# A change to a kernel

A Trainium2 kernel in raw Bass. Each change is traced through the code before it is run; then its result is given, and at the end why.

## The inputs

From the reference program:

~~~python
D_MODEL = 1024
BATCH = 1
SEQ = 256
DEPTH = 2
CHUNK = 64
N_MIXERS = 2
N_ATTN_LAYERS = (DEPTH + 1) // 2
N_REC_LAYERS = DEPTH // 2
N_HEADS = 16
HEAD_DIM = D_MODEL // N_HEADS
LEFT_CHUNKS = 8
BAND_CHUNKS = LEFT_CHUNKS + 1
BAND = BAND_CHUNKS * CHUNK
MAX_REL_DIST = 128
N_REL = 2 * MAX_REL_DIST + 1
NEG_INF = -1e30
D_RNN = D_MODEL
N_RG_BLOCKS = 8
RG_BLOCK = D_RNN // N_RG_BLOCKS
CONV_WIDTH = 4
RG_C = 8.0
D_FF = 4 * D_MODEL
RMS_EPS = 1e-6
DEPTH_2 = 1
HEAD_DIM_2 = 64
ATTN_WIDTH = D_MODEL // 2
N_ATTN_HEADS = ATTN_WIDTH // HEAD_DIM_2
N_KV_HEADS = 2
KV_WIDTH = N_KV_HEADS * HEAD_DIM_2
WINDOW = 128
BLOCK = 128
ROPE_THETA = 500000.0
ROTARY_DIM = HEAD_DIM_2 // 4
POOL_WINDOWS = (2, 4, 8, 16)
N_POOL_GROUPS = len(POOL_WINDOWS)
POOL_WIDTH = D_MODEL // 2
POOL_GROUP_WIDTH = POOL_WIDTH // N_POOL_GROUPS
MIX_WIDTH = ATTN_WIDTH + POOL_WIDTH
IN_WIDTH = ATTN_WIDTH + 2 * KV_WIDTH + POOL_WIDTH
D_FF_2 = 2816
EPS = 1e-6
_drawn_inputs = setup_inputs
def setup_inputs(seed=0):
    out = dict(first_inputs(seed))
    for name, value in second_inputs(seed + 1).items():
        if name != "x":
            out[name + "_2"] = value
    return out
def setup_inputs(seed=0):
    import zlib
    import numpy as np
    out = dict(_drawn_inputs(seed))
    spreads = {}
    factors = {'rec_b_ga': 28.226,
     'rec_b_gx': 8.0,
     'rec_b_o': 4.418,
     'sink_logits_2': 30.501,
     'ffn2_norm_2': 3.067}
    for name, (base, spread) in spreads.items():
        noise = np.random.default_rng([zlib.crc32(name.encode()), seed]).standard_normal(out[name].shape)
        drawn = base * np.exp(spread * noise) if base else spread * noise
        out[name] = jnp.asarray(drawn.astype(out[name].dtype))
    for name, factor in factors.items():
        out[name] = (out[name] * factor).astype(out[name].dtype)
    return out
~~~

## The kernel

This version passes the check below. Parts that the changes do not touch are left out, as marked.

~~~python
from contextlib import ExitStack, contextmanager
import numpy as np
import concourse.bass as bass
from concourse import mybir
F32 = mybir.dt.float32
F32R = mybir.dt.float32r
BF16 = mybir.dt.bfloat16
ACT = mybir.ActivationFunctionType
ALU = mybir.AluOpType
P = 128
S = 256
T = S // P
D = 1024
KB = D // P
EPS = 1e-6
HD = 64
QSCALE = HD ** -0.5
N_HEADS, CHUNK, MAX_REL = 16, 64, 128
CONV = 4
D_FF, D_FF_2 = 4096, 2816
HEADS_2, KV_2, WINDOW, ROT, THETA = 8, 2, 128, 16, 500000.0
POOL_WINDOWS = (2, 4, 8, 16)
PG = len(POOL_WINDOWS)
NEG = -1e30
PIECE = 2048
RING = 3
RAW = 6
LOOK = RING - 1
BODY = 6
VECTORS = [("norm_mix0", 8), ("norm_mlp0", 8), ("norm_mix1", 8), ("norm_mlp1", 8), ("norm_final", 8),
# ... lines 31 to 33 left out
    def __init__(self, count):
        self.count, self.reg = count, None
class Step:
    def __init__(self, c, loop=None, per=0):
        self.c, self.loop, self.per = c, loop, per
    def of(self, mult=1, plus=0):
        return Step(self.c * mult + plus, self.loop, self.per * mult)
    def value(self):
        return self.c if self.loop is None else self.loop.reg * self.per + self.c
    def slot(self, n):
        assert self.loop is None or self.per % n == 0
        return self.c % n
def as_step(x):
    return x if isinstance(x, Step) else Step(x)
class Series:
    def __init__(self, nc, name, unit=1):
        self.sem, self.unit, self.claimed = nc.alloc_semaphore(name), unit, 0
    def claim(self, n):
        self.claimed += n
        return self.claimed - n
class Plan:
    def __init__(self, nc, engines):
        self.queues = {e: [] for e in engines}
        self.done = {e: Series(nc, f"{e}_done") for e in engines}
        self.named, self.loop_now = {}, None
    def op(self, engine, emit, after=(), name=None, signal=None):
        if name:
            assert signal is None and self.loop_now is None and name not in self.named, name
            signal = self.done[engine]
            self.named[name] = (signal, Step(signal.claim(1)))
        self.queues[engine].append((emit, list(after), signal))
    @contextmanager
    def loop(self, count):
        self.loop_now = loop = Loop(count)
        outer, self.queues = self.queues, {e: [] for e in self.queues}
        yield loop
        for e, body in self.queues.items():
            if body:
                outer[e].append((loop, body, None))
        self.queues, self.loop_now = outer, None
    def write(self, engine, e):
        self._write(e, self.queues[engine], {})
    def _write(self, e, entries, met):
        for emit, after, signal in entries:
# ... lines 78 to 97 left out
def steps(plan, first, count, per, body, straight=0):
    turns = (count - straight) // per
    if turns > 1:
        with plan.loop(turns) as loop:
            for k in range(per):
                body(Step(first + k, loop, per))
    else:
        turns = 0
    for k in range(first + turns * per, first + count):
        body(Step(k))
def bcast(ap, *dims):
    return bass.AP(tensor=ap.tensor, offset=ap.offset, ap=[list(ap.ap[0])] + [list(d) for d in dims])
def build(nc, A, out):
    plan = Plan(nc, ("sp", "act", "dve", "pool", "pe"))
    op = plan.op
    def sb(name, shape, dt=F32):
        return nc.alloc_sbuf_tensor(name, shape, dt)[tuple(slice(None) for _ in shape)]
# ... lines 115 to 134 left out
    work = nc.alloc_sbuf_tensor("work", [P, work_bytes // 4], F32)
    bank = [nc.alloc_psum_tensor(f"bank{i}", [P, 512], F32)[:, :] for i in range(8)]
    acc = [[bank[0], bank[1]], [bank[2], bank[3]]]
    RMS_BANK = bank[7]
    def at(kib, *shape):
        n, o = int(np.prod(shape)), int(kib * 256)
        assert (o + n) * 4 <= work_bytes, (kib, shape)
        v = work[:, o:o + n]
        if len(shape) == 1:
            return v
        names = "abcd"[:len(shape)]
        return v.rearrange(f"p ({' '.join(names)}) -> p {' '.join(names)}", **dict(zip(names, shape)))
    def r32(ap):
        return ap.bitcast(F32)
# ... lines 149 to 151 left out
    def col(name, k):
        return cols[:, col_at[name] + k:col_at[name] + k + 1]
    def gain(name):
        return cols[:, col_at[name]:col_at[name] + KB]
    landed = [Series(nc, f"landed{i}", 16) for i in range(RAW)]
# ... lines 157 to 164 left out
    acc_done = Series(nc, "acc_done")
    turned = Series(nc, "turned")
# ... lines 167 to 172 left out
    def load(name, dst, src, engine="pool", after=()):
        const_in[name] = Series(nc, f"in_{name}", 16)
        op(engine, lambda e: e.dma_start(dst, src), after=after, signal=const_in[name])
    def has(name):
        return (const_in[name], 0)
    class Stream:
        n = 0
    def u_src(w, cstep):
        v = w.rearrange("(k p) c -> p k c", p=P)
        return lambda: v[:, :, bass.ds(cstep.value(), 2 * P)]
    def d_src(w, rstep):
        return lambda: w[bass.ds(rstep.value(), 2 * P), :].rearrange("(k p) c -> p k c", p=P)
    def load_piece(n, src, kind):
        n, slot = as_step(n), as_step(n).slot(RAW)
        dst = raw[slot].rearrange("p (k c) -> p k c", k=KB if kind == "U" else 2)
        op("sp", lambda e: e.dma_start(dst, src()), after=[(lo_done, n.of(1, -RAW))] if free(n, RAW) else [],
           signal=landed[slot])
    def free(n, ring):
        return n.loop is not None or n.c >= ring
    def split_hi(n):
        n = as_step(n)
        s, r = n.slot(RING), n.slot(RAW)
        after = [(landed[r], Step(n.c // RAW, n.loop, n.per // RAW))]
        if free(n, RING):
            after.append((used, n.of(1, -RING)))
        op("act", lambda e: e.activation(w_hi[s], raw[r], ACT.Copy), after=after, signal=hi_done)
    def split_lo(n):
        n = as_step(n)
        s, r = n.slot(RING), n.slot(RAW)
        op("dve", lambda e: e.tensor_tensor(w_lo[s], raw[r], r32(w_hi[s]), ALU.subtract),
           after=[(hi_done, n)], signal=lo_done)
    def split_piece(n):
        if as_step(n).loop is not None or as_step(n).c < TOTAL:
            split_hi(n), split_lo(n)
    def split_now(n):
        return [(hi_done, n), (lo_done, n)]
    def u_piece(n, dst, after=(), after_k=None, between=None, freed=None):
# ... lines 210 to 212 left out
        def block(k):
            def emit(e):
                for b in range(2):
                    o = dst[:, b * S:(b + 1) * S]
                    for i, (w, x) in enumerate(((whi, xT_hi), (whi, xT_lo), (wlo, xT_hi))):
                        last = e.matmul(o, w[:, k, b * P:(b + 1) * P], x[:, k, :],
                                        start=(k == 0 and b == 0 and i == 0), stop=(k == KB - 1 and i == 2),
                                        skip_group_check=True)
                return last
            return emit
        for k in range(KB):
            op("pe", block(k), after=(list(after) + split_now(n) if k == 0 else []) + (after_k(k) if after_k else []),
               signal=used if k == KB - 1 else None, name=f"{freed}{k}" if freed and k < KB - 1 else None)
            if after_k and turn_later:
# ... lines 227 to 233 left out
        def emit(e):
            for kk in kks:
                xhi, xlo = lhs(kk, t)
                for x, ws in ((xhi, (whi, wlo)), (xlo, (whi,))):
                    for w in ws:
                        for half in halves:
                            mm = e.matmul(acc[t][half], x, w[:, kk, half * 512:(half + 1) * 512],
                                          start=(first and kk == 0 and x is xhi and w is whi),
                                          stop=(last and kk == 1 and x is xlo), skip_group_check=True)
            return mm
        op("pe", emit, after=after, signal=signal)
    def d_piece(n, lhs, first=False, after=()):
        n = as_step(n)
        for t in range(T):
            d_part(n, lhs, t, (0, 1), (0, 1), first, after=list(after) + split_now(n) if t == 0 else (),
                   signal=used if t == T - 1 else None)
    def last_d_pieces(one, two):
        (n1, lhs1, after1), (n2, lhs2, after2) = one, two
        c = acc_done.claim(2)
        d_part(n1, lhs1, 0, (0, 1), (0, 1), after=list(after1) + split_now(n1))
        d_part(n2, lhs2, 0, (0, 1), (0, 1), last=True, after=list(after2) + split_now(n2), signal=acc_done)
        closing.extend([
            lambda: d_part(n1, lhs1, 1, (0,), (0, 1)),
            lambda: d_part(n1, lhs1, 1, (1,), (0, 1), signal=used),
            lambda: d_part(n2, lhs2, 1, (0, 1), (0,), last=True, signal=acc_done),
            lambda: d_part(n2, lhs2, 1, (0,), (1,)),
            lambda: d_part(n2, lhs2, 1, (1,), (1,), last=True, signal=used)])
        return [[(acc_done, c)] * 2, [(acc_done, c + 1), (used, n2)]]
    closing, split_later = [], []
    def close(n=5):
        for part in closing[:n]:
            part()
        del closing[:n]
    vec_rows = at(0, 2, P)
    VEC_ROWS = [P, ncols - P]
    vec_in = [Series(nc, f"vec_in{g}", 16) for g in range(2)]
    for g, n in enumerate(VEC_ROWS):
        op("act", lambda e, g=g, n=n: e.dma_start(vec_rows[0:n, g, :], A["vectors"][g * P:g * P + n, :]),
           signal=vec_in[g])
    x_in = [Series(nc, f"x_in{t}", 16) for t in range(T)]
    for t in range(T):
        op("sp", lambda e, t=t: e.dma_start(h[:, t, :], A["x"][t * P:(t + 1) * P, :]), signal=x_in[t])
    op("pool", lambda e: e.memset(ident, 0.0), name="ident0")
    op("pool", lambda e: e.affine_select(out=ident, in_=ident, compare_op=ALU.not_equal, fill=1.0, base=0,
                                         pattern=[[-1, P]], channel_multiplier=1), after=["ident0"], name="ident")
    op("pool", lambda e: e.memset(ones, 1.0), name="ones")
    op("pool", lambda e: e.memset(minus_half, -0.5), name="minus_half")
    op("pool", lambda e: e.memset(zeros, 0.0), name="zeros")
    op("act", lambda e: e.activation(tiny[:, 0, 0:1], ones[:, 0:1], ACT.Copy), after=["ones"])
    def turn_vectors(g):
        rows = VEC_ROWS[g]
        return lambda e: e.transpose(bank[0][:, g * P:g * P + rows], vec_rows[0:rows, g, :], ident[0:rows, 0:rows])
    for g in range(2):
        op("pe", turn_vectors(g), after=["ident", (vec_in[g], 0)], name=f"vec_turn{g}")
    op("dve", lambda e: e.tensor_copy(cols, bank[0][:, 0:ncols]), after=["vec_turn1"], name="cols")
    norms, turn_later, QS = [], [], 4
    def turn_h(name, gains, acc0=None, scale=1.0, between=None, x_at=4,
               turn_banks=(5, 6, 7, 0)):
        j = len(norms)
        norms.append(name)
        base = turned.claim(QS * T)
        assert x_full.claim(QS * T) == xhi_done.claim(QS * T) == base == QS * T * j
        assert xlo_done[0].claim(QS) == xlo_done[1].claim(QS) == QS * j
        full = at(x_at, QS, 2 * P)
        banks = [bank[i] for i in turn_banks]
        def add(t, q):
            if acc0 is not None:
                op("dve", lambda e: e.scalar_tensor_tensor(
                    out=h[:, t, q * 2 * P:(q + 1) * 2 * P], in0=acc[t][q // 2][:, (q % 2) * 2 * P:(q % 2 + 1) * 2 * P],
                    scalar=scale, in1=h[:, t, q * 2 * P:(q + 1) * 2 * P], op0=ALU.mult, op1=ALU.add),
                    after=[acc0[t][q // 2]], name=f"{name}_h{t}{q}")
        def turn(t, q):
            def emit(e):
                for i in range(2):
                    k = 2 * q + i
                    tr = e.transpose(banks[q][:, i * P:(i + 1) * P], h[:, t, k * P:(k + 1) * P], ident)
                return tr
            have = [f"{name}_h{t}{q}"] if acc0 is not None else [(x_in[t], 0)]
            op("pe", emit, after=have + ["ident"] + ([(x_full, base + q)] if t else []), signal=turned)
        def gained(t, q):
            op("dve", lambda e: e.tensor_tensor(
                full[:, q, :].rearrange("p (k s) -> p k s", k=2),
                banks[q][:, 0:2 * P].rearrange("p (k s) -> p k s", k=2),
                bcast(gains[:, q * 2:q * 2 + 2], [1, 2], [0, P]), ALU.mult),
                after=[(turned, base + QS * t + q), "cols"] + ([(xlo_done[0], QS * j + q)] if t else []),
                signal=x_full)
        def halves(t, q):
            i = base + QS * t + q
            src = full[:, q, :].rearrange("p (k s) -> p k s", k=2)
            hi, lo = (x[:, q * 2:q * 2 + 2, t * P:(t + 1) * P] for x in (xT_hi, xT_lo))
            op("act", lambda e: e.activation(hi, src, ACT.Copy), after=[(x_full, i)], signal=xhi_done)
            op("dve" if t else "pool", lambda e: e.tensor_tensor(lo, src, r32(hi), ALU.subtract),
               after=[(xhi_done, i)], signal=xlo_done[t])
        junk = at(0, D)
        def square(t):
            have = [f"{name}_h{t}3"] if acc0 is not None else [(x_in[t], 0)]
            op("act", lambda e, t=t: e.activation(junk, h[:, t, :], ACT.Square, accum_out=ssq[:, t:t + 1]),
               after=have + ([f"{name}_ss0"] if t else ["cols"]), name=f"{name}_ss{t}")
        for t in range(T):
            add(t, 0)
            for q in range(QS + 1):
                if q + 1 < QS:
                    add(t, q + 1)
                if q < QS:
                    gained(t, q)
                if q:
# ... lines 340 to 346 left out
        square(0), square(1)
        if acc0 is None:
            for t in range(T):
                for q in range(QS):
                    turn(t, q)
        else:
# ... lines 353 to 359 left out
            turn(1, 1)
            turn_later.extend([lambda q=q: turn(1, q) for q in range(2, QS)])
        for t in range(T):
            make_rstd(f"{name}_r{t}", t, f"{name}_ss{t}")
            last = f"{name}_r{t}"
            if between is not None:
                op("dve", lambda e, t=t: e.scalar_tensor_tensor(
                    out=h[:, t, :], in0=h[:, t, :], scalar=rstd[:, t:t + 1], in1=between, op0=ALU.mult,
                    op1=ALU.mult),
                   after=[last, f"{name}_ss{t}", (turned, base + QS * t + QS - 1), has("norm_final")],
                   name=f"{name}_n{t}")
                op("act", lambda e, t=t: e.activation(junk, h[:, t, :], ACT.Square,
# ... lines 372 to 380 left out
    def make_rstd(name, i, ss):
        v = rstd[:, i:i + 1]
        op("pool", lambda e: e.tensor_scalar(v, ssq[:, i:i + 1], 1.0 / D, EPS, ALU.mult, ALU.add), after=[ss],
           name=f"{name}_v")
        op("pool", lambda e: e.tensor_tensor(v, v, minus_half, ALU.pow), after=[f"{name}_v", "minus_half"],
           name=name)
    def spread_rms(name):
        for t in range(T):
            op("pe", lambda e, t=t: e.matmul(RMS_BANK[:, t * P:(t + 1) * P], ones[:, 0:P], diag[:, t, :],
                                             start=True, stop=True),
               after=[f"{name}_diag{t}", "ones", (xlo_done[1], QS * len(norms) - 1)], name=f"{name}_spread{t}")
        op("dve", lambda e: e.tensor_copy(rms, RMS_BANK[:, 0:S]), after=[f"{name}_spread{T - 1}"],
           name=f"{name}_rms")
    def x_block_ready(j):
        return lambda k: [(xlo_done[t], QS * (j - 1) + k // 2) for t in range(T)]
    def rms_pair():
        return bcast(rms, [0, 2], [1, S])
    def pair(ap):
        return ap.rearrange("p (b s) -> p b s", b=2)
    def feed_forward(name, ups, down, width, straight=0):
        pairs, nu = width // (2 * P), len(ups)
        each, n0, bufs = nu + 1, Stream.n, (3 if nu == 1 else 2)
        b_zt, b_zf = z_t.claim(pairs), z_f.claim(pairs)
        b_zg = z_g.claim(pairs) if nu == 2 else 0
        b_hi, b_lo = zhi_done.claim(pairs), zlo_done.claim(pairs)
        j = len(norms)
        tmp = [at(0, 2 * S), at(2, 2 * S), at(4, 2 * S)]
        def ups_at(p):
            return Step(n0) if p.loop is None and p.c == 0 else p.of(each, n0 - 1)
        def d_at(p):
            return p.of(each, n0 + each - 1) if p.loop is None and p.c == pairs - 1 \
                else p.of(each, n0 + 2 * each - 2)
        def psum_of(p, i):
            return bank[4 + p.slot(bufs) * nu + i]
        def up(p):
            n = ups_at(p)
            for i, w in enumerate(ups):
                load_piece(n.of(1, i), u_src(w, p.of(2 * P)), "U")
            for i in range(nu):
                after = []
                if free(p, bufs):
                    after = [(z_t, p.of(1, b_zt - bufs))]
                first = p.loop is None and p.c == 0 and i == 0
                u_piece(n.of(1, i), psum_of(p, i), after=after, after_k=x_block_ready(j) if first else None)
        def down_of(p):
            n = d_at(p)
            load_piece(n, d_src(down, p.of(2 * P)), "D")
            s = p.slot(bufs)
            return n, lambda kk, t: (z_hi[:, s, kk * S + t * P:kk * S + (t + 1) * P],
                                     z_lo[:, s, kk * S + t * P:kk * S + (t + 1) * P]), \
                [(zhi_done, p.of(1, b_hi)), (zlo_done, p.of(1, b_lo))]
# ... lines 432 to 465 left out
        def turn(p):
            up(p)
            n, lhs, after = down_of(p.of(1, -1))
            d_piece(n, lhs, after=after)
            n = ups_at(p)
            for i in range(each - 1):
                split_piece(n.of(1, i + LOOK))
            finish_z(p)
            split_piece(n.of(1, each - 1 + LOOK))
# ... lines 475 to 487 left out
    def project(name, w, order, ready):
        n0, pieces = Stream.n, []
        for m, i in enumerate(order):
            load_piece(n0 + m, d_src(w, Step(i * 2 * P)), "D")
            pieces.append((Step(n0 + m), lambda kk, t, i=i: (xT_hi[:, 2 * i + kk, t * P:(t + 1) * P],
                                                             xT_lo[:, 2 * i + kk, t * P:(t + 1) * P]), ready(i)))
            if m < len(order) - 2:
                d_piece(*pieces[m][:2], first=(m == 0), after=pieces[m][2])
            if m < len(order) - 1:
                split_piece(n0 + m + LOOK)
        split_later.append(n0 + len(order) - 1 + LOOK)
        Stream.n += len(order)
        return last_d_pieces(*pieces[-2:])
    def attention(name, pairs, widths, masks, qT, kT, v, o, pt, pp, ready, sinks=False, stage_mask=None):
        A_ = {k: Series(nc, f"{name}_{k}") for k in
# ... lines 503 to 508 left out
        def prev(series, j, n=1, plus=0):
            return [(series, j.of(n, plus))] if j.loop is not None or j.c * n + plus >= 0 else []
        def split_qk(j):
            for i, (x, xh, xl) in enumerate(((qT, q_hi, q_lo), (kT, k_hi, k_lo))):
                op("act", lambda e, x=x, xh=xh: e.activation(xh, x[:, bass.ds(j.value(), 1), :].squeeze(1)
                                                             if j.loop else x[:, j.c, :], ACT.Copy),
                   after=prev(A_["s"], j, 2, -1) + ready, signal=A_["qkhi"])
                op("dve", lambda e, x=x, xh=xh, xl=xl: e.tensor_tensor(
                    xl, x[:, bass.ds(j.value(), 1), :].squeeze(1) if j.loop else x[:, j.c, :], r32(xh),
                    ALU.subtract), after=[(A_["qkhi"], j.of(2, i))], signal=A_["qklo"])
        def scores(j):
            for hd in range(2):
                r = slice(hd * HD, (hd + 1) * HD)
                def emit(e, r=r, hd=hd):
                    for t in range(T):
                        dst = bank[4 + hd][:, off[t]:off[t] + widths[t]]
                        for i, (q_, k_) in enumerate(((q_hi, k_hi), (q_hi, k_lo), (q_lo, k_hi))):
                            mm = e.matmul(dst, q_[r, t * P:(t + 1) * P], k_[r, 0:widths[t]], start=(i == 0),
                                          stop=(i == 2))
                    return mm
                op("pe", emit, after=[(A_["qklo"], j.of(2, 1))] + prev(A_["tm"], j, 4, 2 * hd - 3),
                   signal=A_["s"])
# ... lines 531 to 544 left out
                def sink_of(e):
                    s_ = sink[:, bass.ds(j.of(2, hd).value(), 1)] if j.loop else sink[:, j.c * 2 + hd:j.c * 2 + hd + 1]
                    return s_
# ... lines 548 to 555 left out
        def exps(j, hd):
            for t in range(T):
                sl = slice(off[t], off[t] + widths[t])
                c = 2 * hd + t
                op("act", lambda e, sl=sl, c=c: e.activation(pp[hd][:, sl], pp[hd][:, sl], ACT.Exp,
                                                             bias=nm[:, c:c + 1], accum_out=sm[:, c:c + 1]),
                   after=[(A_["nm"], j.of(2, hd))], signal=A_["ex"] if t == T - 1 else None)
            if sinks and hd == 1:
                op("act", lambda e: e.activation(es, sd, ACT.Exp), after=[(A_["sd"], j.of(4, 3))],
                   signal=A_["es"])
        def turn_weights(j):
            for hd in range(2):
                def emit(e, hd=hd):
                    for i, (t, kt) in enumerate(tiles):
                        a = off[t] + kt * P
                        tr = e.transpose(bank[6 + hd][:, i * P:(i + 1) * P], pp[hd][:, a:a + P], ident)
                    return tr
                op("pe", emit, after=[(A_["ex"], j.of(2, hd))] + prev(A_[f"pt{hd}"], j, 1, -1),
                   signal=A_["tr"])
        def copy_turned(j, hd):
            n = len(tiles) * P
            after = [(A_["tr"], j.of(2, hd))] + prev(A_["pv"], j, 1, -1)
            if hd:
                op("act", lambda e: e.activation(pt[hd][:, 0:n], bank[6 + hd][:, 0:n], ACT.Copy), after=after,
                   signal=A_["pt1"])
            else:
                op("dve", lambda e: e.tensor_copy(pt[hd][:, 0:n], bank[6 + hd][:, 0:n]), after=after,
                   signal=A_["pt0"])
        def apply_weights(j):
            def emit(e):
                for hd in range(2):
                    for t in range(T):
                        mine = [(i, kt) for i, (tt, kt) in enumerate(tiles) if tt == t]
                        for m, (i, kt) in enumerate(mine):
                            src = v[:, kt, bass.ds(j.of(P).value(), P)] if j.loop else \
                                v[:, kt, j.c * P:(j.c + 1) * P]
                            mm = e.matmul(bank[0][:, (2 * hd + t) * P:(2 * hd + t + 1) * P],
                                          pt[hd][:, i * P:(i + 1) * P], src, start=(m == 0),
                                          stop=(m == len(mine) - 1))
                return mm
            op("pe", emit, after=[(A_["pt0"], j), (A_["pt1"], j)] + prev(A_["o"], j, 1, -1) + ready,
               signal=A_["pv"])
        def recips(j):
            done = [(A_["ex"], j.of(2, 1))]
            if sinks:
                op("dve", lambda e: e.tensor_tensor(sm, sm, es, ALU.add), after=done + [(A_["es"], j)],
                   signal=A_["sa"])
                done = [(A_["sa"], j)]
            op("dve", lambda e: e.reciprocal(rc, sm), after=done + prev(A_["o"], j, 1, -1), signal=A_["rc"])
        def store_o(j):
            def emit(e):
                dst = o[:, bass.ds(j.value(), 1), :, :].squeeze(1) if j.loop else o[:, j.c, :, :]
                return e.tensor_tensor(dst.rearrange("p t (h d) -> p h t d", h=2),
                                       bass.AP(tensor=bank[0].tensor, offset=bank[0].offset,
                                               ap=[list(bank[0].ap[0]), [2 * P + HD, 2], [P, 2], [1, HD]]),
                                       bcast(rc, [2, 2], [1, 2], [0, HD]), ALU.mult)
            op("dve", emit, after=[(A_["pv"], j), (A_["rc"], j), (A_["qklo"], j.of(2, 1))], signal=A_["o"])
# ... lines 613 to 615 left out
        def side(j):
            if stage_mask:
                op("pool", lambda e: stage_mask(e, j), after=prev(A_["tm"], j, 4, -1) + ready, signal=A_["msk"])
            if sinks:
                op("pool", lambda e: e.tensor_copy(sink_pair, sink[:, bass.ds(j.of(2).value(), 2)] if j.loop
                                                   else sink[:, 2 * j.c:2 * j.c + 2]),
                   after=prev(A_["sd"], j, 4, -1) + [has("sink")], signal=A_["sx"])
        def turn(j, more):
            side(j)
            scores(j)
            before = j.of(1, -1)
            have_before = j.loop is not None or j.c > 0
            if have_before:
                recips(before)
                turn_weights(before)
            if more:
                split_qk_act(j.of(1, 1))
            if have_before:
                copy_turned(before, 1)
            mask_and_max(j, 0)
            exps(j, 0)
            if have_before:
                copy_turned(before, 0)
            mask_and_max(j, 1)
            exps(j, 1)
            if more:
                split_qk_dve(j.of(1, 1))
            if have_before:
                apply_weights(before)
                store_o(before)
        def split_qk_act(j):
            q = plan.queues["dve"]
            k = len(q)
            split_qk(j)
            held.extend(q[k:])
            del q[k:]
        def split_qk_dve(j):
            plan.queues["dve"].extend(held)
            held.clear()
# ... lines 655 to 670 left out
            def emit(e, m=m, dst=dst):
                for i in range(4):
                    tr = e.transpose(dst[:, i * P:(i + 1) * P], o[:, 2 * m + i // 2, i % 2, :], ident)
                return tr
# ... lines 675 to 684 left out
    TOTAL = 4 + 8 + 4 + 2 * (D_FF // 256) + 8 + 4 + 2 * (D_FF // 256) + 3 * (D_FF_2 // 256) + 5 + 4 \
        + 3 * (D_FF_2 // 256)
    for n in range(LOOK):
        split_piece(n)
    turn_h("L0", gain("norm_mix0"), x_at=40, turn_banks=(5, 6, 7, 4))
    ER, FAR = 384, 2 * MAX_REL
    table, er = at(2, FAR + 1), at(4, ER)
    load("rel", table[0:N_HEADS, :], A["rel"], engine="pool")
    op("dve", lambda e: e.tensor_copy(er[0:N_HEADS, 0:FAR], table[0:N_HEADS, 1:FAR + 1]), after=[has("rel")],
       name="er_near")
    op("dve", lambda e: e.tensor_copy(er[0:N_HEADS, FAR:ER], bcast(table[0:N_HEADS, FAR:FAR + 1], [0, ER - FAR])),
       name="er_far")
    er_dram = nc.dram_tensor("er_scratch", [N_HEADS, ER], F32, kind="Internal").ap()
# ... lines 698 to 700 left out
    load("bias", falling, bass.AP(tensor=er_dram.tensor, offset=0, ap=[[1, P], [ER, N_HEADS], [1, S]]), engine="pool",
         after=[(er_out, 0)])
    op("pool", lambda e: e.tensor_copy(bias, falling[:, :, ::-1]), after=[has("bias")], name="bias_rising")
    op("pool", lambda e: e.memset(bias[0:CHUNK, :, S - CHUNK:], NEG), after=["bias_rising"], name="bias")
    load("gate_a", gate_w[:, 0], A["w_ga"].rearrange("n c e -> c n e"), engine="pool")
# ... lines 706 to 714 left out
    def small(fn, extra_after=()):
        prior = [chain[-1]] if chain else ["cols"]
        chain.append(f"sp{len(chain)}")
        op("dve", fn, after=prior + list(extra_after), name=chain[-1])
    small(lambda e: e.tensor_scalar(sp[0], a_, -1.0, None, ALU.mult))
    small(lambda e: e.tensor_tensor(sp[1], a_, sp[0], ALU.min))
    op("act", lambda e: e.activation(sp[2], sp[1], ACT.Exp), after=[chain[-1]], name="sp_exp")
    small(lambda e: e.tensor_scalar(sp[3], sp[2], 2.0, None, ALU.add), ["sp_exp"])
    small(lambda e: e.reciprocal(sp[4], sp[3]))
    small(lambda e: e.tensor_tensor(sp[3], sp[2], sp[4], ALU.mult))
    small(lambda e: e.tensor_tensor(sp[4], sp[3], sp[3], ALU.mult))
    TERMS = 9
    small(lambda e: e.tensor_scalar(sp[5], sp[4], 1.0 / (2 * TERMS + 1), 1.0 / (2 * TERMS - 1), ALU.mult, ALU.add))
    for m in range(TERMS - 2, -1, -1):
        small(lambda e: e.tensor_tensor(sp[5], sp[5], sp[4], ALU.mult))
        small(lambda e, m=m: e.tensor_scalar(sp[5], sp[5], 1.0 / (2 * m + 1), None, ALU.add))
    small(lambda e: e.tensor_tensor(sp[5], sp[5], sp[3], ALU.mult))
    small(lambda e: e.tensor_scalar(sp[0], sp[0], 0.0, None, ALU.max))
    small(lambda e: e.scalar_tensor_tensor(out=sp[5], in0=sp[5], scalar=2.0, in1=sp[0], op0=ALU.mult, op1=ALU.add))
    small(lambda e: e.tensor_scalar(spp, sp[5], 8.0, None, ALU.mult))
    small(lambda e: e.tensor_scalar(spn, sp[5], -8.0, None, ALU.mult))
    small(lambda e: e.tensor_tensor(gg, cols[:, col_at["norm_final"]:col_at["norm_final"] + KB],
                                    cols[:, col_at["ffn1_norm"]:col_at["ffn1_norm"] + KB], ALU.mult))
    def vec(name, i=0):
        return cols[:, col_at[name] + i * KB:col_at[name] + (i + 1) * KB]
    small(lambda e: e.tensor_tensor(conv_bias, vec("conv_w"), vec("conv_w", 1), ALU.add))
    for tap in range(2, CONV):
        small(lambda e, tap=tap: e.tensor_tensor(conv_bias, conv_bias, vec("conv_w", tap), ALU.add))
    small(lambda e: e.tensor_tensor(conv_bias, conv_bias, vec("b_in"), ALU.mult))
    small(lambda e: e.tensor_tensor(conv_bias, conv_bias, vec("conv_b"), ALU.add))
    w_qkv = A["w_qkv"]
    qT, kT, v = at(24, KB, S), at(32, KB, S), None
    j0 = len(norms)
    acc0 = project("v", w_qkv[:, 2 * D:3 * D], range(4),
                   lambda i: [(xlo_done[t], QS * (j0 - 1) + i) for t in range(T)])
    close()
    v = vbuf = sb("v", [P, T, D])
    for t in range(T):
        for half in range(2):
            op("act", lambda e, t=t, half=half: e.activation(v[:, t, half * 512:(half + 1) * 512], acc[t][half],
                                                             ACT.Copy, scale=rstd[:, t:t + 1]),
               after=[acc0[t][half], f"L0_r{t}"], name=f"v{t}{half}")
    split_piece(split_later.pop())
    spread_rms("L0")
# ... lines 759 to 764 left out
        to = (qT if p < 4 else kT)[:, 2 * (p % 4):2 * (p % 4) + 2, :]
        op("dve", lambda e, to=to, dst=dst, p=p: e.scalar_tensor_tensor(
            out=to, in0=pair(dst), scalar=QSCALE if p < 4 else 1.0, in1=rms_pair(), op0=ALU.mult, op1=ALU.mult),
           after=[(used, n0 + p), "L0_rms"] + ([chain[-1], "bias_rising"] if p == 0 else []), signal=z_t)
    Stream.n += 8
    stage = sb("stage", [P, 2, S])
    def stage_bias(e, j):
        src = bias[:, bass.ds(j.of(2).value(), 2), :] if j.loop else bias[:, 2 * j.c:2 * j.c + 2, :]
        return e.tensor_copy(stage, src)
    pp = [at(0, 384), at(1.5, 384)]
    pt = [at(3, 384), at(4.5, 384)]
    mb = attention("a1", KB, [P, S], lambda hd, t: stage[:, hd, S - [P, S][t]:], qT, kT, v,
                   o=qT.rearrange("p j (t c) -> p j t c", t=T), pt=pt, pp=pp,
                   ready=[(z_t, b_zt + 7), "v11", "bias", "L0_ss1"],
                   stage_mask=stage_bias)
    a0 = project("wo", A["w_o"], range(4), lambda i: [(mix_lo, mb + i)])
    turn_h("M0", gain("norm_mlp0"), a0)
    a0 = feed_forward("M0", [A["w1"][0]], A["w2"][0], D_FF)
    turn_h("L1", gain("norm_mix1"), a0)
    BP = S + CONV - 1
    xb, xc, rr, nt = at(4, KB, BP), at(13, KB, S), at(21, KB, S), at(29, KB, S)
    ig, sq = [at(37 + i, S) for i in range(2)], [at(39 + i, S) for i in range(2)]
    bo = at(41, D)
    load("b_o", bo, bass.AP(tensor=A["b_o"].tensor, offset=A["b_o"].offset, ap=[[0, P], [1, D]]), after=["L1_h13"])
    for t in range(T):
        op("pool", lambda e, t=t: e.tensor_tensor(h[:, t, :], h[:, t, :], bo, ALU.add),
           after=[has("b_o"), (turned, QS * T * len(norms) - 1), f"L1_ss{t}"], name=f"h_bo{t}")
    op("dve", lambda e: e.tensor_scalar(xb[:, :, 0:CONV - 1],
                                        bcast(cols[:, col_at["b_in"]:col_at["b_in"] + 1], [1, KB], [0, CONV - 1]),
                                        -1.0, None, ALU.mult),
       after=["L1_ss1", (xlo_done[1], QS * len(norms) - 1)], name="conv_pad")
    w_in = A["w_in"]
    n0, b_zt, j1 = Stream.n, z_t.claim(8), len(norms)
    def x_pair(p):
        op("dve", lambda e: e.tensor_tensor(xb[:, 2 * p:2 * p + 2, CONV - 1:], pair(bank[4 + p % 3]), rms_pair(),
                                            ALU.mult), after=[(used, n0 + p), "L1_rms", "L1_ss1"], signal=z_t)
    def conv(p):
        for n in (2 * p, 2 * p + 1):
            op("pool", lambda e, n=n: e.tensor_scalar(xc[:, n, :], xb[:, n, 0:S], col("conv_w", n),
                                                      conv_bias[:, n:n + 1], ALU.mult, ALU.add),
               after=[(z_t, b_zt + p), "conv_pad"], name=f"conv{n}_0")
        for n in (2 * p, 2 * p + 1):
            for tap in range(1, CONV):
                op("dve", lambda e, n=n, tap=tap: e.scalar_tensor_tensor(
                    out=xc[:, n, :], in0=xb[:, n, tap:tap + S], scalar=col("conv_w", tap * KB + n), in1=xc[:, n, :],
                    op0=ALU.mult, op1=ALU.add), after=[f"conv{n}_{tap - 1}"], name=f"conv{n}_{tap}")
    def gates(n):
        dst = bank[n % 4]
        def emit(e):
            e.matmul(dst[:, 0:S], gate_w[:, 0, n, :], xc[:, n, :], start=True, stop=True)
            return e.matmul(dst[:, S:2 * S], gate_w[:, 1, n, :], xc[:, n, :], start=True, stop=True)
        op("pe", emit, after=[f"conv{n}_{CONV - 1}", has("gate_a"), has("gate_x")] +
           ([f"ig{n - 4}"] if n >= 4 else []), name=f"gates{n}")
        op("act", lambda e: e.activation(rr[:, n, :], dst[:, 0:S], ACT.Sigmoid, bias=col("b_ga", n)),
           after=[f"gates{n}", chain[-1]], name=f"r{n}")
        op("act", lambda e: e.activation(ig[n % 2], dst[:, S:2 * S], ACT.Sigmoid, bias=col("b_gx", n)),
           after=[f"bx{n - 2}"] if n >= 2 else [], name=f"ig{n}")
        op("act", lambda e: e.activation(nt[:, n, :], rr[:, n, :], ACT.Tanh, scale=spp[:, n:n + 1]),
           after=[f"r{n}"], name=f"nt{n}")
        op("pool", lambda e: e.tensor_tensor(xc[:, n, :], xc[:, n, :], ig[n % 2], ALU.mult), after=[f"ig{n}"],
           name=f"bx{n}")
    def decays():
        for n in range(KB):
            op("act", lambda e, n=n: e.activation(rr[:, n, :], rr[:, n, :], ACT.Exp, scale=spn[:, n:n + 1]),
               after=[f"nt{n}"], name=f"a{n}")
            op("pool", lambda e, n=n: e.tensor_tensor(sq[n % 2], rr[:, n, :], rr[:, n, :], ALU.mult),
               after=[f"a{n}"] + ([f"m{n - 2}"] if n >= 2 else []), name=f"sq{n}")
            op("dve", lambda e, n=n: e.scalar_tensor_tensor(out=nt[:, n, :], in0=sq[n % 2], scalar=1.0,
                                                            in1=nt[:, n, :], op0=ALU.add, op1=ALU.mult),
               after=[f"sq{n}"], name=f"m{n}")
    def scans():
        for n in range(KB):
            op("act", lambda e, n=n: e.activation(nt[:, n, :], nt[:, n, :], ACT.Sqrt), after=[f"m{n}"],
               name=f"mult{n}")
            op("dve" if n < KB // 2 else "pool", lambda e, n=n: e.tensor_tensor(xc[:, n, :], xc[:, n, :],
                                                                                nt[:, n, :], ALU.mult),
               after=[f"mult{n}", f"bx{n}"], name=f"b{n}")
            op("dve", lambda e, n=n: e.tensor_tensor_scan(nt[:, n, :], rr[:, n, :], xc[:, n, :], 0.0, ALU.mult,
                                                          ALU.add), after=[f"b{n}"], name=f"hs{n}")
    def y_pair(p):
        op("dve", lambda e: e.tensor_tensor(xb[:, 2 * p:2 * p + 2, 0:S], pair(bank[[5, 6, 7, 4][p]]), rms_pair(),
                                            ALU.mult),
           after=[(used, n0 + 4 + p)] + [f"conv{n}_{CONV - 1}" for n in range(2 * p, 2 * p + 2)], signal=z_t)
    def mixed(p):
        for n in (2 * p, 2 * p + 1):
            op("act", lambda e, n=n: e.activation(xb[:, n, 0:S], xb[:, n, 0:S], ACT.Gelu_apprx_tanh,
                                                  bias=col("b_in", KB + n)), after=[(z_t, b_zt + 4 + p)],
               name=f"y{n}")
            op("dve", lambda e, n=n: e.tensor_tensor(xc[:, n, :], xb[:, n, 0:S], nt[:, n, :], ALU.mult),
               after=[f"y{n}", f"hs{n}"], name=f"o{n}")
        for n in (2 * p, 2 * p + 1):
            op("act", lambda e, n=n: e.activation(xT_hi[:, n, :], xc[:, n, :], ACT.Copy),
               after=[f"o{n}", f"xT_read{n}" if n < KB - 1 else (used, n0 + 7)], signal=mix_hi)
            op("dve", lambda e, n=n: e.tensor_tensor(xT_lo[:, n, :], xc[:, n, :], r32(xT_hi[:, n, :]), ALU.subtract),
               after=[(mix_hi, mbr + n)], signal=mix_lo)
    mbr = mix_hi.claim(KB)
    assert mix_lo.claim(KB) == mbr
    def rec_piece(m, leave=None, convolve=None, gate=None):
        load_piece(n0 + m, u_src(w_in, Step(m * 2 * P)), "U")
        if m + LOOK < 8:
            split_hi(n0 + m + LOOK)
        if leave:
            leave(m - 1 if m <= 4 else m - 5)
        if m + LOOK < 8:
            split_lo(n0 + m + LOOK)
        if convolve:
            conv(m - 1)
        after = [(z_t, b_zt + m - 3)] if m == 3 else []
        between = {3: lambda: gates(2 * m - 4), 6: lambda: gates(2 * m - 3)} if gate else None
        u_piece(n0 + m, bank[4 + m % 3] if m < 4 else bank[[5, 6, 7, 4][m - 4]], after=after +
                ([(z_t, b_zt + {4: 1, 5: 2, 6: 2, 7: 3}[m])] if m >= 4 else []) +
                (["L1_rms"] if m == 6 else []),
                after_k=x_block_ready(j1) if m == 0 else None, between=between, freed="xT_read" if m == 7 else None)
    rec_piece(0)
    spread_rms("L1")
    rec_piece(1, x_pair, True)
    rec_piece(2, x_pair, True, True)
    rec_piece(3, x_pair, True, True)
    rec_piece(4, x_pair, True, True)
    rec_piece(5, y_pair, False, True)
    decays()
    rec_piece(6, y_pair)
    split_piece(n0 + 8)
    scans()
    rec_piece(7, y_pair)
    mixed(0)
    split_piece(n0 + 9)
    y_pair(3)
    mixed(1), mixed(2), mixed(3)
    Stream.n += 8
    a0 = project("rec_wo", A["rec_w_o"], range(4), lambda i: [(mix_lo, mbr + 2 * i + 1)])
    turn_h("M1", gain("norm_mlp1"), a0)
    nf = at(8, D)
    load("norm_final", nf, bass.AP(tensor=A["norm_final"].tensor, offset=A["norm_final"].offset,
                                   ap=[[0, P], [1, D]]), after=["M1_h13"])
    a0 = feed_forward("M1", [A["w1"][1]], A["w2"][1], D_FF)
    turn_h("F1", gg, a0, between=nf)
    a0 = feed_forward("F1", [A["f1_gate"], A["f1_up"]], A["f1_down"], D_FF_2)
    turn_h("X", gain("mix_norm"), a0, scale=0.5)
    q2, k2, v2 = at(24, 4, S), at(28, 4, S), vbuf.rearrange("p t (a b) -> p t a b", a=2)[:, :, 0, :]
    cs_t, mats, mask2 = at(18, 2, S), at(20, 5, P), at(32, T, S)
    pc, csum, dd = at(4, PG, S), at(8, 9 * 32 + 3)[:, 0:S + 17], [at(10 + i, S) for i in range(2)]
    inv, kv = at(36, PG, 2, S), at(12, 2 * S)
    qf, tq = at(14, 2 * S), at(16, 2 * S)
    load("tables", cs_t, A["rope"], after=["X_h13"])
    load("mats", mats, A["mats"], after=["X_h13"])
    load("mask2", mask2, A["mask2"], after=["X_h13"])
    load("inv", inv.rearrange("p g w s -> p (g w s)"),
         bass.AP(tensor=A["inv"].tensor, offset=A["inv"].offset, ap=[[0, P], [1, PG * 2 * S]]), after=["X_h13"])
    w2_in = A["w_in2"]
    j2, n0, b_zt = len(norms), Stream.n, z_t.claim(5)
    first_col = [768, 1024, 512, 0, 256]
    def mix_piece(m):
        load_piece(n0 + m, u_src(w2_in, Step(first_col[m])), "U")
        u_piece(n0 + m, bank[4 + m % 3], after=[(z_t, b_zt + m - 3)] if m >= 3 else [],
                after_k=x_block_ready(j2) if m == 0 else None)
        split_piece(n0 + m + LOOK)
    def leave(m, dst, scale=1.0, after=()):
        op("dve", lambda e: e.scalar_tensor_tensor(out=dst, in0=pair(bank[4 + m % 3]), scalar=scale, in1=rms_pair(),
                                                   op0=ALU.mult, op1=ALU.mult),
           after=[(used, n0 + m), "X_rms", "X_ss1"] + list(after), signal=z_t)
    op("pool", lambda e: e.memset(csum[:, 0:9], 0.0), after=["X_ss1", (xlo_done[1], QS * len(norms) - 1)], name="csum0")
    def pool_group(g):
        half = POOL_WINDOWS[g] // 2
        op("dve", lambda e: e.tensor_tensor_scan(csum[:, 9:9 + S], ones, pc[:, g, :], 0.0, ALU.mult, ALU.add),
           after=[(z_t, b_zt + g // 2), "csum0"] + ([f"d{g - 1}_2"] if g else []), name=f"cs{g}_0")
        op("dve", lambda e: e.tensor_copy(csum[:, 9 + S:17 + S], bcast(csum[:, 8 + S:9 + S], [0, 8])),
           after=[f"cs{g}_0"], name=f"cs{g}_1")
        for w in range(2):
# ... lines 934 to 937 left out
            op("pool", lambda e, w=w: e.tensor_tensor(dd[w], dd[w], inv[:, g, w, :], ALU.mult),
               after=[has("inv"), f"d{g}_{1 + w}"], name=f"e{g}_{w}")
        op("pool", lambda e: e.tensor_tensor(dd[0], dd[0], dd[1], ALU.add), after=[f"e{g}_0", f"e{g}_1"],
           name=f"mean{g}")
        op("pool", lambda e: e.tensor_tensor(pc[:, g, :], dd[0], pc[:, g, :], ALU.subtract), after=[f"mean{g}"],
           name=f"pool{g}")
    def pool_product(g):
        op("pe", lambda e: e.matmul(bank[2 + g // 2][:, (g % 2) * S:(g % 2 + 1) * S], pool_w[:, g, :], pc[:, g, :],
                                    start=True, stop=True), after=[f"pool{g}", has("pool_w")], name=f"pool_y{g}")
    cos, sin = cs_t[:, 0, :], cs_t[:, 1, :]
    def two(ap):
        return bcast(ap, [0, 2], [1, S])
# ... lines 950 to 960 left out
    for g in range(KV_2):
        def emit(e, g=g):
            e.matmul(bank[g][:, 0:S], mats[:, 1 + 2 * g, :], kv[:, 0:S], start=True, stop=True)
            return e.matmul(bank[g][:, S:2 * S], mats[:, 2 + 2 * g, :], kv[:, 0:S], start=True, stop=True)
        op("pe", emit, after=[(z_t, b_zt + 2), has("mats")], name=f"k_rot{g}")
    for t in range(T):
        op("pe", lambda e, t=t: e.transpose(bank[7][:, t * P:(t + 1) * P], kv[:, S + t * P:S + (t + 1) * P], ident),
# ... lines 968 to 974 left out
    for g in range(KV_2):
        op("dve", lambda e, g=g: e.tensor_tensor(tq[:, 0:S], bank[g][:, 0:S], cos, ALU.mult),
           after=[f"k_rot{g}", has("tables")] + ([f"k2_{g - 1}"] if g else []), name=f"kc{g}")
        op("dve", lambda e, g=g: e.tensor_tensor(tq[:, S:2 * S], bank[g][:, S:2 * S], sin, ALU.mult), name=f"ks{g}")
        op("dve", lambda e, g=g: e.tensor_tensor(k2[:, 2 * g:2 * g + 2, :], two(tq[:, 0:S]), two(tq[:, S:2 * S]),
                                                 ALU.add), after=[f"kc{g}", f"ks{g}"], name=f"k2_{g}")
    def rope_q(m):
        i = m - 3
        leave(m, pair(qf), scale=QSCALE, after=["k2_1"] if i == 0 else ["q2_0", "qsin0"])
        op("pe", lambda e: e.matmul(bank[i], mats[:, 0, :], qf, start=True, stop=True),
           after=[(z_t, b_zt + m), "k2_1"], name=f"q_rot{i}")
        op("dve", lambda e: e.tensor_tensor(q2[:, 2 * i:2 * i + 2, :], pair(qf), two(cos), ALU.mult),
           after=[(z_t, b_zt + m)], name=f"qcos{i}")
        op("dve", lambda e: e.tensor_tensor(pair(tq), pair(bank[i]), two(sin), ALU.mult), after=[f"q_rot{i}"],
           name=f"qsin{i}")
        op("dve", lambda e: e.tensor_tensor(q2[:, 2 * i:2 * i + 2, :], q2[:, 2 * i:2 * i + 2, :], pair(tq), ALU.add),
           after=[f"qcos{i}", f"qsin{i}"], name=f"q2_{i}")
    mix_piece(4)
# ... lines 993 to 1007 left out
    ma = attention("a2", HEADS_2 // 2, [S, S], lambda hd, t: mask2[:, t, :], q2, k2, v2,
                   o=q2.rearrange("p j (t c) -> p j t c", t=T), pt=pt2, pp=pp2,
                   ready=["q2_1", "v2_11", has("mask2"), "pool3"], sinks=True)
    a0 = project("w_out", A["w_out"], [2, 3, 0, 1],
                 lambda i: [(mix_lo, mp + 2 * (i - 2) + 1)] if i >= 2 else [(mix_lo, ma + i)])
    turn_h("F2", gain("ffn2_norm"), a0)
    load("norm_last", nf, bass.AP(tensor=A["norm_last"].tensor, offset=A["norm_last"].offset,
                                  ap=[[0, P], [1, D]]), after=["F2_h13"])
    a0 = feed_forward("F2", [A["f2_gate"], A["f2_up"]], A["f2_down"], D_FF_2, straight=2)
# ... lines 1017 to 1038 left out
        def _(e):
            plan.write("sp", e)
        @block.scalar
        def _(e):
            plan.write("act", e)
        @block.vector
        def _(e):
            plan.write("dve", e)
        @block.gpsimd
        def _(e):
            plan.write("pool", e)
        @block.tensor
        def _(e):
            plan.write("pe", e)
# ... lines 1053 to 1083 left out
def kernel(**inputs):
    import concourse.bacc as bacc
    from concourse.bass_utils import run_bass_kernel_spmd
    def flat(name, *shape):
        return np.ascontiguousarray(inputs[name]).reshape(shape)
# ... lines 1089 to 1110 left out
    A = {k: nc.dram_tensor(f"in_{k}", a.shape, F32, kind="ExternalInput").ap() for k, a in arrays.items()}
    out = nc.dram_tensor("out", (1, S, D), F32, kind="ExternalOutput").ap()
# ... lines 1113 to 1116 left out
~~~

## The check

Each version is built for the chip and then run in the instruction-level simulator with its race detector on. The run must end, and the outputs must be finite and agree with the reference within bounds. A version can fail by a data race, a semaphore race, a deadlock, NaN or inf, wrong values, a read of memory that it has not written, or a refusal by the build. The simulator fills memory that was never written with NaN and refuses most reads of bytes that still belong to an earlier tile.

## Change 1, to the kernel above

~~~diff
--- before.py
+++ after.py
@@ -288,7 +288,7 @@
     op("dve", lambda e: e.tensor_copy(cols, bank[0][:, 0:ncols]), after=["vec_turn1"], name="cols")
     norms, turn_later, QS = [], [], 4
     def turn_h(name, gains, acc0=None, scale=1.0, between=None, x_at=4,
-               turn_banks=(5, 6, 7, 0)):
+               turn_banks=(5, 6, 7, 0), h_ready=()):
         j = len(norms)
         norms.append(name)
         base = turned.claim(QS * T)
@@ -301,7 +301,7 @@
                 op("dve", lambda e: e.scalar_tensor_tensor(
                     out=h[:, t, q * 2 * P:(q + 1) * 2 * P], in0=acc[t][q // 2][:, (q % 2) * 2 * P:(q % 2 + 1) * 2 * P],
                     scalar=scale, in1=h[:, t, q * 2 * P:(q + 1) * 2 * P], op0=ALU.mult, op1=ALU.add),
-                    after=[acc0[t][q // 2]], name=f"{name}_h{t}{q}")
+                    after=[acc0[t][q // 2]] + list(h_ready), name=f"{name}_h{t}{q}")
         def turn(t, q):
             def emit(e):
                 for i in range(2):
@@ -786,9 +786,6 @@
     ig, sq = [at(37 + i, S) for i in range(2)], [at(39 + i, S) for i in range(2)]
     bo = at(41, D)
     load("b_o", bo, bass.AP(tensor=A["b_o"].tensor, offset=A["b_o"].offset, ap=[[0, P], [1, D]]), after=["L1_h13"])
-    for t in range(T):
-        op("pool", lambda e, t=t: e.tensor_tensor(h[:, t, :], h[:, t, :], bo, ALU.add),
-           after=[has("b_o"), (turned, QS * T * len(norms) - 1), f"L1_ss{t}"], name=f"h_bo{t}")
     op("dve", lambda e: e.tensor_scalar(xb[:, :, 0:CONV - 1],
                                         bcast(cols[:, col_at["b_in"]:col_at["b_in"] + 1], [1, KB], [0, CONV - 1]),
                                         -1.0, None, ALU.mult),
@@ -832,10 +829,12 @@
             op("dve", lambda e, n=n: e.scalar_tensor_tensor(out=nt[:, n, :], in0=sq[n % 2], scalar=1.0,
                                                             in1=nt[:, n, :], op0=ALU.add, op1=ALU.mult),
                after=[f"sq{n}"], name=f"m{n}")
-    def scans():
+    def roots():
         for n in range(KB):
             op("act", lambda e, n=n: e.activation(nt[:, n, :], nt[:, n, :], ACT.Sqrt), after=[f"m{n}"],
                name=f"mult{n}")
+    def scans(blocks):
+        for n in blocks:
             op("dve" if n < KB // 2 else "pool", lambda e, n=n: e.tensor_tensor(xc[:, n, :], xc[:, n, :],
                                                                                 nt[:, n, :], ALU.mult),
                after=[f"mult{n}", f"bx{n}"], name=f"b{n}")
@@ -885,15 +884,22 @@
     decays()
     rec_piece(6, y_pair)
     split_piece(n0 + 8)
-    scans()
-    rec_piece(7, y_pair)
+    roots()
+    scans(range(0, 4))
+    rec_piece(7)
     mixed(0)
+    scans(range(4, 8))
     split_piece(n0 + 9)
+    y_pair(2)
+    mixed(1)
     y_pair(3)
-    mixed(1), mixed(2), mixed(3)
+    mixed(2), mixed(3)
+    for t in range(T):
+        op("pool", lambda e, t=t: e.tensor_tensor(h[:, t, :], h[:, t, :], bo, ALU.add),
+           after=[has("b_o"), (turned, QS * T * len(norms) - 1), f"L1_ss{t}"], name=f"h_bo{t}")
     Stream.n += 8
     a0 = project("rec_wo", A["rec_w_o"], range(4), lambda i: [(mix_lo, mbr + 2 * i + 1)])
-    turn_h("M1", gain("norm_mlp1"), a0)
+    turn_h("M1", gain("norm_mlp1"), a0, h_ready=["h_bo1"])
     nf = at(8, D)
     load("norm_final", nf, bass.AP(tensor=A["norm_final"].tensor, offset=A["norm_final"].offset,
                                    ap=[[0, P], [1, D]]), after=["M1_h13"])
~~~

### Trace

1. The hunks, in order.
   - `turn_h` gains `h_ready=()`.
   - `add` appends `list(h_ready)` to the waits of `{name}_h{t}{q}` (DVE, writes `h`).
   - The two pool ops `h_bo0`, `h_bo1` leave the start of the recurrent layer (`h`, `bo` at 41 to 45 KiB).
   - `scans()` splits into `roots()` (ACT `mult0..7` on `nt`) and `scans(blocks)` (`b{n}`, `hs{n}` on `xc`, `nt`, `rr`).
   - The tail is reordered: `roots`, `scans(0..3)`, piece 7 without a leave, `mixed(0)`, `scans(4..7)`, split of n0+9, `y_pair(2)`, `mixed(1)`, `y_pair(3)`, `mixed(2)`, `mixed(3)`, then `h_bo0`, `h_bo1` on pool. This touches banks 4 to 7, `xb`, `xc`, and series `z_t`, `mix_hi`, `mix_lo`.
   - `turn_h("M1", ...)` gets `h_ready=["h_bo1"]`.

2. Parameter and names. `after=[acc0[t][q // 2]] + list(h_ready)` gives an unchanged list for the default tuple. For M1 each add waits on `acc0` and on "h_bo1". The name is registered by `op("pool", ..., name=f"h_bo{t}")` before `turn_h("M1")` is called. Each name is still declared once, since the old loop is deleted. `_write` is partly left out, but string waits of this form are used throughout.

3. Does M1_h wait only for the second half of `h`? A named op takes `Step(signal.claim(1))` in the pool's `done` series. `h_bo0` claims c and `h_bo1` claims c+1, so the awaited count needs both increments. The Trainium skill's GPSIMD page says a Pool instruction completes when all eight cores have drained their writes. Both rows of `h` are therefore written before any M1 add. M1_h00 touches only t=0 and waits longer than it needs, which is harmless.

4. Readers of `h` before the moved add. `h_bo{t}` waits `(turned, QS * T * len(norms) - 1)`. Norms so far are L0, M0 and L1, so len is 3, both at the old site and at the new site, because M1 is appended only later inside `turn_h`. The value is 4*2*3-1 = 23, the last L1 transpose. `L1_ss{t}` covers ACT's square. Apart from the last L1 transposes, which `turned` 23 covers, nothing between reads or writes `h`: pieces, convs, gates and scans use `xT`, `xb`, `xc`, `rr`, `nt`. The sum is still (h + bo) and then + acc, so arithmetic order is unchanged.

5. Does `bo` survive until then? It covers 41 to 45 KiB. Tenants in this layer: `xb` 4 to about 12.1, `xc` 13 to 21, `rr` 21 to 29, `nt` 29 to 37, `ig` 37 to 39, `sq` 39 to 41. None overlaps. M1's `junk` is 0 to 4 and `full` 4 to 8, and `nf` is 8 to 12. Any later writer there follows M1_h, which follows `h_bo1`. Its first read still waits `has("b_o")`.

6. Waits that left with the removed block. Pool formerly met `turned` 23, L1_ss and b_o before `conv`. Does a conv now start too soon? `conv0_0` waits `(z_t, b_zt + 0)` and "conv_pad". The x_pair behind that z_t waits "L1_ss1" and "L1_rms"; `conv_pad` waits "L1_ss1" and the last `xlo_done[1]`. The pool reads `xb` that both of these wrote and writes `xc` at 13 to 21, where neither `full` nor `junk` of L1 lies. Those waits carry the ordering without h_bo.

7. `z_t` order. Signals on DVE are x_pair 0..3, then y_pair(0) in piece 5, y_pair(1) in piece 6, then y_pair(2) and y_pair(3). Indexes b_zt+0..7 keep their meaning. `mixed(0)` waits b_zt+4, `mixed(1)` +5, `mixed(2)` +6, `mixed(3)` +7, all placed after their leaves.

8. `rec_piece(7)` with defaults: `leave`, `convolve` and `gate` are None, so only the load and `u_piece` remain (m+LOOK = 9, no split). It writes bank 4 after `(z_t, b_zt+3)`, and x_pair(3) reads bank 4+3%3 = 4. The later y_pair(2) reads `bank[7]` after `(used, n0+6)`. Is bank 7 rewritten before that read? Piece 7 writes bank 4 and `project` writes banks 0 to 3. M1's transposes write bank 7 only after M1_h02, whose acc needs all mix blocks; block 4 needs y4, which waits for y_pair(2)'s z_t. Bank 7 is safe, and bank 4 likewise through y_pair(3) and blocks 6 and 7.

9. DVE queue, for a cycle: b0, hs0 .. b3, hs3; o0, o1; lo0, lo1; hs4..hs7; split_lo(n0+9); y_pair(2); o2, o3, lo2, lo3; y_pair(3); the rest.
   - b0 waits mult0 on ACT, which waits m0, earlier on DVE. ACT then reaches y0 after mult7, which waits m7, also earlier.
   - lo0 waits `mix_hi` of block 0. ACT's copy waits o0 and `xT_read0`, from PE piece 7. That piece needs the n0+7 splits, issued in `rec_piece(5)`, and z_t b_zt+3. All are earlier.
   - hs4 waits b4 on pool, which waits mult4 and bx4. Pool order is bx, sq, b4..b7, with nothing of M1 ahead.
   - split_lo(n0+9) waits ACT's split_hi, which waits `used` n0+6 and its landing. y_pair(2) waits the same piece; y_pair(3) waits `used` n0+7, and piece 7 needs nothing from y_pair(2) or later.
   No cycle appears.

10. ACT queue: split_hi(n0+8), mult0..7, y0, y1, hi0, hi1, split_hi(n0+9), y2 and so on. y4 waits z_t b_zt+6. The ops ahead of it, hi2 and hi3, need o2 and o3, which come after y_pair(2) on DVE and need only y2, y3, hs2, hs3. The queue advances.

11. `mixed(p)` against scans. o0 overwrites `xc` block 0 after hs0. o4 and o5 wait hs4 and hs5, emitted earlier. Blocks 4..7 of `xc` are disjoint from `mixed(0)`. y_pair(2) writes `xb` blocks 4 and 5 after "conv4_3" and "conv5_3".

12. Does a weaker `mix_lo` let `project` in too soon? Of `mix_lo` its first piece waits only for mbr+1, and mixed(0) no longer follows hs7. `project` writes banks 0 to 3, which gates(4..7) used: bank 3 is read by r7 and ig7. o0 waits "y0", whose ACT count lies above those of r7 and ig7, so that count requires their increments. The chain then runs o0, hi0, lo0, PE. Bank reads are finished before the start matmul; `d_part` shows the destination as `acc[t][half]`. What PE writes in gates precedes those reads.

13. `xT` reuse. hi{n} waits `xT_read{n}`, and block 7 waits `(used, n0+7)`, so piece 7's PE reads end first. lo{n} follows hi{n} through `mix_hi`. For i=3 `project` waits mbr+7. `mix_hi` and `mix_lo` increments remain blocks 0..7 in order.

14. M1 adds waiting on pool: could pool be stuck behind something of M1? `h_bo0` and `h_bo1` sit directly after b7; M1's `halves` and the norm_final load follow. b_o has its wait on L1_h13 only. M1_h00 is therefore reached. The new pool add takes two SBUF inputs and an SBUF output over 128 partitions, the same operands as before, so legality is unchanged.

15. Weighing. The riskiest new access is the late pool write to `h` against M1's DVE read-modify-write; `h_ready=["h_bo1"]` closes it explicitly. The second is `project` entering banks 0 to 3 before hs7, closed by o0's wait on "y0". Every waited count has its producer ahead of it. Residual risk lies in unseen lines of `_write` and `u_piece`. The forecast is a pass.

Verdict before the run: it passes the check (chance of passing: 92 in 100).

### Result

The version passed the check.

## Why change 1 passed

A near version failed with a data race:

~~~text
RaceCondition: Single-core race (core 0)
READ(h) without proper synchronization with prior op WRITE(h) which is Pool instruction #87, but this READ is only synchronized with Pool instructions through #86.
Prior Instruction I-3120 :  PL TensorTensor wait:S[turned]>=24 out=[dt.float32@h_set:[[2048, 128], [1, 1024]]] in=[dt.float32@h_set:[[2048, 128], [1, 1024]], dt.float32@work_set+10496:[[12032, 128], [1, 1024]]] op=AluOpType.add  update:S[pool_done]++1
[cut]
~~~

From that version to this one:

~~~diff
--- before.py
+++ after.py
@@ -289,5 +289,5 @@
     norms, turn_later, QS = [], [], 4
     def turn_h(name, gains, acc0=None, scale=1.0, between=None, x_at=4,
-               turn_banks=(5, 6, 7, 0)):
+               turn_banks=(5, 6, 7, 0), h_ready=()):
         j = len(norms)
         norms.append(name)
@@ -302,5 +302,5 @@
                     out=h[:, t, q * 2 * P:(q + 1) * 2 * P], in0=acc[t][q // 2][:, (q % 2) * 2 * P:(q % 2 + 1) * 2 * P],
                     scalar=scale, in1=h[:, t, q * 2 * P:(q + 1) * 2 * P], op0=ALU.mult, op1=ALU.add),
-                    after=[acc0[t][q // 2]], name=f"{name}_h{t}{q}")
+                    after=[acc0[t][q // 2]] + list(h_ready), name=f"{name}_h{t}{q}")
         def turn(t, q):
             def emit(e):
@@ -900,5 +900,5 @@
     Stream.n += 8
     a0 = project("rec_wo", A["rec_w_o"], range(4), lambda i: [(mix_lo, mbr + 2 * i + 1)])
-    turn_h("M1", gain("norm_mlp1"), a0)
+    turn_h("M1", gain("norm_mlp1"), a0, h_ready=["h_bo1"])
     nf = at(8, D)
     load("norm_final", nf, bass.AP(tensor=A["norm_final"].tensor, offset=A["norm_final"].offset,
~~~

The fragile place is the late `h_bo{t}` add on Pool. It reads and rewrites `h[:, t, :]`, and M1's DVE adds then read and rewrite the same bytes. The call `turn_h("M1", gain("norm_mlp1"), a0, h_ready=["h_bo1"])` and `after=[acc0[t][q // 2]] + list(h_ready)` order the two. `h_bo1` is the later Pool increment of `pool_done`, so its count covers both halves.

The near version lacks exactly these lines, and its add waits only for `acc0`, which depends on the mixer and not on `h_bo`. The message names I-3120, a Pool add with `wait:S[turned]>=24`, writing `h_set` at offset 0 from `work_set+10496` (10496 × 4 bytes = 41 KiB, `bo`): this is `h_bo0`, Pool instruction #87. The reader is known only through #86. The message cuts off the reader's name; likely it is `M1_h00`, with #86 being `b7`, met through `hs7`.

In the kernel before the change, `h_bo{t}` preceded the convs on Pool. DVE's wait on `conv{n}_0` in the same `pool_done` series then covered it.

The deciding rule, from the message and the code, is that a read of `h` on another engine than the writer's needs a wait, direct or through other engines, that covers the write.

On a chip. No chip run of this version is shown, and a pass in the simulator leaves that open.

The trace in hindsight. The forecast was right. Steps 3 and 15 decided it: `h_bo1` is waited for by name, and its count also includes `h_bo0`. Recounted: `turned` index 4 × 2 × 3 − 1 = 23, which the message shows as >=24; `bo` at 41 KiB, which agrees with offset 10496; piece 7 in bank 4; `used` n0+6 for the split of n0+9. The pass settles, in the simulator, the doubts about a queue cycle, banks 4 and 7, and `project` entering banks 0 to 3. Steps 2, 8 and 12 lean in part on `_write`, `u_piece`, `turn_h` or `d_part`, which are partly left out.

To carry over. When an in-place update moves later on its engine's queue, list the consumers that were covered only by later counts of that engine's semaphore, and check that each now waits, directly or through other engines, for the moved instruction's own count or a later one.
